# A change to a kernel

A Trainium2 kernel in raw Bass. Each change is traced through the code before it is run; then its result is given, and at the end why.

## The inputs

From the reference program:

~~~python
D_MODEL = 1024
BATCH = 1
SEQ = 256
DEPTH = 2
DEC_BATCH = 8
DEC_SEQ = 8
PAST_LEN = 2048
PAGE_SIZE = 128
POOL_GROUPS = 4
POOL_GROUP_DIM = 128
POOL_WIDTH = POOL_GROUPS * POOL_GROUP_DIM
POOL_WINDOWS = (2, 4, 8, 16)
POOL_BUF = max(POOL_WINDOWS) - 1
POOL_OUT_GROUP = D_MODEL // POOL_GROUPS
CONV_WIDTH = 512
CONV_KERNEL = 31
CONV_BUF = CONV_KERNEL - 1
DN_HEADS = 4
DN_DK = 128
DN_DV = 128
DN_QK = DN_HEADS * DN_DK
DN_V = DN_HEADS * DN_DV
QKV_WIDTH = 2 * DN_QK + DN_V
SHORT_KERNEL = 4
SHORT_BUF = SHORT_KERNEL - 1
CHUNK = 64
N_BRANCH = 3
POOL_OFF = 0
CONV_A_OFF = POOL_OFF + POOL_WIDTH
CONV_B_OFF = CONV_A_OFF + CONV_WIDTH
QKV_OFF = CONV_B_OFF + CONV_WIDTH
Z_OFF = QKV_OFF + QKV_WIDTH
DNA_OFF = Z_OFF + DN_V
DNB_OFF = DNA_OFF + DN_HEADS
GATE_OFF = DNB_OFF + DN_HEADS
IN_COLS = GATE_OFF + N_BRANCH * D_MODEL
D_FF = 2816
N_EXPERTS = 8
TOP_K = 2
D_FF_EXPERT = 1408
N_DENSE = (DEPTH + 1) // 2
N_MOE = DEPTH // 2
DEEPNORM_ALPHA = (2 * DEPTH) ** 0.25
~~~

The reference program's inputs, by name, type and shape:

~~~text
x_prompt: float32 [1, 256, 1024]
x_sample: float32 [8, 8, 1024]
state_pool: float32 [2, 8, 15, 512]
state_conv: float32 [2, 8, 30, 512]
state_qkv_conv: float32 [2, 8, 3, 1536]
state_delta: float32 [2, 8, 4, 128, 128]
w_in: float32 [2, 1024, 6664]
w_pool: float32 [2, 4, 128, 256]
pool_scale: float32 [2, 1024]
w_dw: float32 [2, 31, 512]
b_dw: float32 [2, 512]
conv_ln_g: float32 [2, 512]
conv_ln_b: float32 [2, 512]
w_conv_out: float32 [2, 512, 1024]
w_short: float32 [2, 4, 1536]
a_log: float32 [2, 4]
dt_bias: float32 [2, 4]
dn_norm_g: float32 [2, 128]
w_dn_out: float32 [2, 512, 1024]
w_out: float32 [2, 1024, 1024]
ln1_g: float32 [2, 1024]
ln1_b: float32 [2, 1024]
ffn_wg: float32 [1, 1024, 2816]
ffn_wu: float32 [1, 1024, 2816]
ffn_wd: float32 [1, 2816, 1024]
w_router: float32 [1, 1024, 8]
b_router: float32 [1, 8]
moe_wg: float32 [1, 8, 1024, 1408]
moe_wu: float32 [1, 8, 1024, 1408]
moe_wd: float32 [1, 8, 1408, 1024]
ln2_g: float32 [2, 1024]
ln2_b: float32 [2, 1024]
~~~

## The kernel

This version passes the check below. Parts that the changes do not touch are left out, as marked.

~~~python
import numpy as np
DEPTH, D, SEQ, NSEQ, TS = 2, 1024, 256, 8, 8
T = SEQ + NSEQ * TS
KT = D // 128
H = 4
CK, SK_, PB = 31, 4, 15
CB, SB = CK - 1, SK_ - 1
FT = 11
NE = 8
CAP = 128
ALPHA = (2 * DEPTH) ** 0.25
CHUNK = 64
WINDOWS = (2, 4, 8, 16)
GATE_OFF = 3592
UNIT = 1024
# ... lines 16 to 27 left out
NOUT = 6 + 1 + H
# ... lines 29 to 33 left out
WIN = 72
SCAT = 3
PAR = {}
_at = 0
for _n, _w in (("w_dw", 4 * CK), ("b_dw", 4), ("cg", 4), ("cb", 4), ("w_short", 12 * SK_), ("pscale", 8),
               ("dn_g", 1), ("ln1_g", 8), ("ln1_b", 8), ("ln2_g", 8), ("ln2_b", 8), ("a_log", 4), ("dt", 4)):
    PAR[_n] = (_at, _w)
    _at += _w
# ... lines 42 to 48 stand in the diff
    CON[_n] = (_at, _w)
    _at += _w
NCON = _at
def build(nc, io):
    import concourse.bass as bass
    from concourse import mybir
    from contextlib import ExitStack
    f32, f32r = mybir.dt.float32, mybir.dt.float32r
    ALU, ACT, AX = mybir.AluOpType, mybir.ActivationFunctionType, mybir.AxisListType
    ctx = ExitStack()
    with ctx:
        base = (nc.sbuf_base + 31) // 32 * 32
        def size(shape):
            return (int(np.prod(shape[1:])) * 4 + 31) // 32 * 32
        def lay(at, *plan):
            out = []
            for name, shape, dt in plan:
                assert base + at + size(shape) <= nc.sbuf_usable_end, (name, base + at + size(shape))
                out.append(nc.alloc_sbuf_tensor_at(name, shape, dt, offset=base + at))
# ... lines 68 to 74 stand in the diff
            ("raw", [128, 3, 2, UNIT], f32),
            ("Wh", [128, 3, UNIT], f32r), ("Wl", [128, 3, UNIT], f32r),
            ("wsm", [128, 8 * KT + NE * KT + 64], f32),
            ("sq", [128, 2, T], f32), ("std", [128, T], f32), ("rstd", [128, T], f32),
            ("ab", [128, 3, 8], f32),
            ("sc", [128, 9, 3, 4], f32),
            ("gs", [128, 4, 8], f32),
# ... lines 82 to 88 stand in the diff
        wab = wsm[:, WAB:WRT].rearrange("p (k n) -> p k n", n=8)
        wrt = wsm[:, WRT:BRT].rearrange("p (k n) -> p k n", n=NE)
        brt = wsm[:, BRT:BRT + NE]
        assert WRT + NE * (KT - 1) + WIN <= 8 * KT + NE * KT + 64
        (G, EXT) = lay(TOP, ("G", [128, 24, T], f32))
        (cxp, cxs, pxp, pxs, E1) = lay(EXT, ("cxp", [128, H, CB + SEQ], f32), ("cxs", [128, H, NSEQ, CB + TS], f32),
                                       ("pxp", [128, H, PB + SEQ], f32), ("pxs", [128, H, NSEQ, PB + TS], f32))
        (Ss, E2) = lay(EXT, ("Ss", [128, H, NSEQ, 128], f32))
        (qxp, qxs, qh, qT, kT, vT, Z, S, oT, tp, ts, TEMP) = lay(
            max(E1, E2), ("qxp", [128, 2, SB + SEQ], f32), ("qxs", [128, 2, NSEQ, SB + TS], f32),
            ("qh", [128, 12, NSEQ, SB], f32),
            ("qT", [128, H, T], f32), ("kT", [128, H, T], f32), ("vT", [128, H, T], f32), ("Z", [128, H, T], f32),
            ("S", [128, H, 128], f32), ("oT", [128, H, T], f32),
            ("tp", [128, 12, SB], f32), ("ts", [128, 12, NSEQ, SB], f32))
        (NT, YY, vb, kb, eg, aT, decT, dif, cacc, XX, T1, NN, kd, yb, E3) = lay(
            TEMP, *[(n, [128, H, 128], f32) for n in ("NT", "YY", "vb", "kb", "eg", "aT", "decT")],
            ("dif", [128, H, T], f32),
# ... lines 106 to 112 stand in the diff
        (Mh, Ml, E5) = lay(TEMP, ("Mh", [128, KT, T], f32r), ("Ml", [128, KT, T], f32r))
        (fh, fl, fraw, HT) = lay(TOP, ("fh", [128, 3, FUNIT], f32r), ("fl", [128, 3, FUNIT], f32r),
                                 ("fraw", [128, 5, FUNIT], f32))
        (Hh, Hl, acc, gbc, sg, hf, E6) = lay(HT, ("Hh", [128, FT, T], f32r), ("Hl", [128, FT, T], f32r),
                                             ("acc", [128, KT, T], f32), ("gbc", [128, NE, T], f32),
                                             ("sg", [128, 2, T], f32), ("hf", [128, 2, T], f32))
        (gexp, _) = lay(HT, ("gexp", [128, NE, 128], f32))
        (mraw, mh, ml, sg1, ACC) = lay(TOP, ("mraw", [128, MRAW, FUNIT], f32), ("mh", [128, MS, FUNIT], f32r),
                                       ("ml", [128, MS, FUNIT], f32r), ("sg1", [128, FUNIT], f32))
        assert ACC == HT + 2 * size([128, FT, T])
        (yh0, yl0, yh1, rk, rc, _) = lay(ACC + size([128, KT, T]), ("yh0", [128, D], f32r), ("yl0", [128, D], f32r),
                                         ("yh1", [128, D], f32r), ("rk", [128, 5, 3, NE], f32), ("rc", [128, 2, 3, NE, NE], f32))
        (yl1, _) = lay(SQAT, ("yl1", [128, D], f32r))
        assert size([1, D]) <= size([1, NE * KT + 64]) + size([1, 2, T]) + size([1, T])
        yh, yl = (yh0, yh1), (yl0, yl1)
        (sqx, _) = lay(sum(size(s) for s in ([1, NCON], [1, DEPTH, NPAR], [1, KT, T])), ("sqx", [128, KT, T], f32))
        XS = sum(size(s) for s in ([1, NCON], [1, DEPTH, NPAR], [1, KT, T]))
        (xeh, xel, xth, xtl, hTh, hTl, PT, Pm, E7) = lay(
# ... lines 131 to 134 left out
        assert E7 <= XS + 2 * size([1, KT, T]) + 12 * UNIT * 4
        (xg, xs, _) = lay(XS + size([1, 2, KT, 2 * CAP]) + size([1, KT, 2 * CAP]), ("xg", [128, 3, D], f32), ("xs", [128, 3, D], f32))
        (xf, _) = lay(E7 - size([1, FT, CAP]) - size([1, 2, T]) - size([1, 2, 3, 2, CAP]), ("xf", [128, D], f32))
        x_tok = nc.dram_tensor("x_tok", (T + 1, D), f32).ap()
        PS = [ctx.enter_context(nc.psum_tensor(f"ps{i}", [128, 512], f32)) for i in range(8)]
        def sem(name):
            return ctx.enter_context(nc.semaphore(name))
        def C(name, rows=128):
            o, w = CON[name]
            return con[0:rows, o:o + w]
        def ones(rows=128, n=128):
            return C("ones", rows).broadcast_to([rows, n])
        def picked(i):
            o, _ = CON["pick"]
# ... lines 149 to 154 stand in the diff
        def over(ap, n):
            return ap.unsqueeze(1).broadcast_to([ap.shape[0], n, ap.shape[1]])
        def along(ap, n):
            return ap.unsqueeze(2).broadcast_to([ap.shape[0], ap.shape[1], n])
        xa_in, xb_in, par_in, con_in, qh_in = sem("xa_in"), sem("xb_in"), sem("par_in"), sem("con_in"), sem("qh_in")
        state_in, ss_in, out_done = sem("state_in"), sem("ss_in"), sem("out_done")
        raw_in = [sem(f"raw_in{i}") for i in range(3)]
        w_hi, w_lo, unit_done = sem("w_hi"), sem("w_lo"), sem("unit_done")
        first_in, first_hi, first_lo = sem("first_in"), sem("first_hi"), sem("first_lo")
        evict_act, evict_dve = sem("evict_act"), sem("evict_dve")
        hist_zero, vch, ach = sem("hist_zero"), sem("vch"), sem("ach")
# ... lines 166 to 171 stand in the diff
        ln_std, ln_norm, aff_done, caff_done = sem("ln_std"), sem("ln_norm"), sem("aff_done"), sem("caff_done")
        yp_seen = sem("yp_seen")
        csig, csilu = sem("csig"), sem("csilu")
        split_hi, split_lo = sem("split_hi"), sem("split_lo")
        yp_done, mix_done = sem("yp_done"), sem("mix_done")
        dmm, d_act, d_dve = sem("dmm"), sem("d_act"), sem("d_dve")
# ... lines 178 to 188 left out
        ab_made, ab_moved, rt_made, rt_moved = sem("ab_made"), sem("ab_moved"), sem("rt_made"), sem("rt_moved")
# ... lines 190 to 258 left out
        def shifts(l, w):
            return 16 * l + 8 * (w - 1)
# ... lines 261 to 354 left out
        def _(sp):
# ... lines 356 to 382 left out
            for l in range(DEPTH):
# ... lines 384 to 396 left out
                if l == 0:
                    load_block(l, 1)
                    for dst, src in ((con[:, :], io["con"]), (wrt[:, :, :], io["w_router"]), (brt[:, :], io["b_router"])):
                        sp.dma_start(dst, src).then_inc(con_in, 16)
                for dst, src in ((wab[:, :, :], io["w_ab"][l]), (cxs[:, :, :, :], io["st_conv"][l]),
                                 (pxs[:, :, :, :], io["st_pool"][l])):
                    sp.dma_start(dst, src).then_inc(state_in, 16)
# ... lines 404 to 439 left out
            for m in range(0, KT, 2):
                sp.wait_ge(aff_done, shifts(DEPTH, 1) - KT + m + 2)
# ... lines 442 to 444 left out
        def _(pool):
# ... lines 446 to 453 left out
            def tap(l, i, k):
# ... lines 455 to 459 left out
                pool.tensor_tensor(cacc[:, i, :], cacc[:, i, :], G[:, 20 + n % 4, :], ALU.add).then_inc(tap_added, 1)
            def token_rows():
# ... lines 462 to 464 left out
                for t in range(3):
                    r = rows(t)
                    pool.tensor_tensor(xs[0:r, t, :], xtl[0:r, t, :].bitcast(f32), xth[0:r, t, :].bitcast(f32),
                                       ALU.add).then_inc(tok_sum, 1)
# ... lines 469 to 474 left out
            def fetch(e):
# ... lines 476 to 478 left out
                pool.indirect_dma_start(xg[:, e % 2, :], None, x_tok[:, :],
                                        bass.IndirectOffsetOnAxis(ap=row[:, e:e + 1], axis=0)).then_inc(xg_in[e % 2], 16)
# ... lines 481 to 506 left out
        def _(act):
            steps = [0]
            def link(ins):
                steps[0] += 1
                ins.then_inc(ach, 1)
                act.wait_ge(ach, steps[0])
# ... lines 513 to 526 left out
            def unit(l, u):
# ... lines 528 to 532 left out
                if u < U_AB:
# ... lines 534 to 538 left out
                    if u == 5:
                        act.wait_ge(state_in, 48 * (l + 1))
                        act.wait_ge(par_in, 16)
                        act.wait_ge(con_in, 48)
                    act.activation(qxs[:, u % 2, :, 0:SB], qh[:, u, :, :], ACT.Copy)
                    act.activation(tp[:, u, :], bank[:, SEQ - SB:SEQ], ACT.Copy)
                    act.activation(ts[:, u, :, :], sa[:, :, TS - SB:TS], ACT.Copy).then_inc(tails_done, 1)
                    act.activation(qxp[:, u % 2, SB:], pr, ACT.Copy)
                    act.activation(qxs[:, u % 2, :, SB:], sa, ACT.Copy).then_inc(evict_act, 1)
# ... lines 548 to 581 left out
            def tap(l, i, k):
# ... lines 583 to 592 left out
                ins = act.activation(dst[:, SEQ:T].rearrange("p (b t) -> p b t", b=NSEQ), cxs[:, i, :, k:k + TS], f,
# ... lines 594 to 614 left out
            def ab_part(l, stage):
                if stage == 0:
                    act.wait_ge(ab_made, l + 1)
                    act.activation(std[0:WIN, :], PS[6][0:WIN, 0:T], ACT.Copy).then_inc(ab_moved, 1)
                    return
                act.wait_ge(ab_done, l + 1)
# ... lines 621 to 627 stand in the diff
                act.activation(tmp3[:, 2, 0, :], par[:, l, PAR["a_log"][0]:PAR["a_log"][0] + 4], ACT.Exp).then_inc(ab_act, 1)
                act.activation(sc[:, 1, :, :], ab[:, :, 4:8], ACT.Tanh, scale=0.5).then_inc(ab_act, 1)
            def ln(l, w):
                k, n0 = 8, ln_at(l, w)
# ... lines 632 to 635 left out
                act.activation(warm[:, :], C("ones", 1), ACT.Sqrt)
# ... lines 637 to 642 left out
                if (l, w) == (DEPTH - 1, 2):
                    for m in range(k):
                        act.wait_ge(ln_norm, n0 + m + 1)
                        act.activation(X[:, m, :], X[:, m, :], ACT.Identity, bias=P(l, "ln2_b", m)).then_inc(aff_done, 1)
# ... lines 647 to 654 left out
                for m in range(k):
                    act.wait_ge(ln_norm, n0 + m + 1)
                    act.activation(Xh[:, m, :], X[:, m, :], ACT.Identity, bias=P(l, ("ln1_b", "ln2_b")[w - 1], m))\
# ... lines 658 to 673 left out
            def dsplit(l, i):
# ... lines 675 to 677 left out
                act.activation(dh[:, i, :] if i < 3 else Xh[:, 7, :], dif[:, i, :], ACT.Copy).then_inc(split_hi, 1)
            def csplit(l):
                for m in range(4):
                    act.wait_ge(csilu, l * 4 + m + 1)
                    act.activation(Xh[:, m, :], cacc[:, m, :], ACT.Copy, scale=0.5).then_inc(split_hi, 1)
            def delta(l, t, name):
# ... lines 684 to 698 left out
                elif name == "gc":
# ... lines 700 to 703 left out
                    act.activation(gs[:, :, :], b[:, 16:48].rearrange("p (h n) -> p h n", h=H), ACT.Exp).then_inc(inc, 1)
# ... lines 705 to 725 left out
                elif name == "v":
                    act.activation(vn[0:r, :, :], b[0:r, :].rearrange("p (h n) -> p h n", h=H), ACT.Copy).then_inc(inc, 1)
# ... lines 728 to 739 left out
            def rms(l, h):
                act.wait_ge(o_made, l * 4 + h + 1)
                act.activation(Xh[:, 4 + h, :], oT[:, h, :], ACT.Copy).then_inc(split_hi, 1)
# ... lines 743 to 779 left out
            def router(l):
                act.wait_ge(rt_made, 1)
                act.activation(std[0:WIN, :], PS[6][0:WIN, 0:T], ACT.Copy).then_inc(rt_moved, 1)
# ... lines 783 to 795 left out
            def experts():
# ... lines 797 to 821 left out
                for n in range(MT):
# ... lines 823 to 827 left out
                    if (i == 4 and e == 0) or (i == 7 and e % 2 == 0 and e < NE - 2):
                        p = 0 if i == 4 else e // 2 + 1
                        act.wait_ge(m_gs, p + 1)
                        act.activation(gslot[:, 2 * p:2 * p + 2], PS[3][:, 0:4:2], ACT.Copy).then_inc(m_gsc, 1)
# ... lines 832 to 851 left out
            for m in range(KT):
                if m % 4 == 0:
                    act.wait_ge(xa_in if m < 4 else xb_in, 16)
                act.activation(Xh[:, m, :], X[:, m, :], ACT.Copy).then_inc(split_hi, 1)
                if m % 4 == 3:
                    head(m // 4)
            for l in range(DEPTH):
# ... lines 859 to 887 left out
                else:
                    router(l)
                    experts()
                    with act.If(overflow(act)):
                        act.wait_ge(m_acc, 4 * NE)
                        for m in range(KT):
                            act.activation(Xh[:, m, :], X[:, m, :], ACT.Copy).then_inc(split_hi, 1)
# ... lines 895 to 898 left out
        def _(pe):
# ... lines 900 to 903 left out
            def part(l, u, p):
# ... lines 905 to 922 left out
                elif u == U_YP:
                    for m in (2 * p, 2 * p + 1):
# ... lines 925 to 927 left out
                        xh, xl = (dh[:, p, :], dl[:, p, :]) if p < 3 else (Xh[:, 7, :], Xl[:, 7, :])
# ... lines 929 to 933 left out
                else:
# ... lines 935 to 938 left out
                    for k in (2 * (p % 2), 2 * (p % 2) + 1):
# ... lines 940 to 942 left out
                        ins = mm3(gbank(l, g + m)[:, 0:T], hi[:, c], lo[:, c], Xh[:, k0 + k, :], Xl[:, k0 + k, :],
# ... lines 944 to 946 left out
            def ssq(l, i):
                if (l, i) == (0, 0):
                    pe.wait_ge(con_in, 48)
                pe.wait_ge(sqr_done, l * 8 + i + 1)
# ... lines 951 to 958 stand in the diff
            def by_token(bank, done):
                for t in range(3):
                    ins = pe.transpose(bank[0:rows(t), WIN * t:WIN * t + WIN], std[0:WIN, cols(t)], C("ident", WIN)[:, 0:WIN])
# ... lines 962 to 969 stand in the diff
            def ln(l, w):
                k, n0 = 8, ln_at(l, w)
                if w == 1:
                    pe.wait_ge(*read(l, 2, "s31"))
# ... lines 974 to 977 left out
                pe.matmul(PS[6][:, 0:T], ones(), rstd[:, :], start=True, stop=True).then_inc(ln_sum, 1)
                for m in range(k):
                    pe.wait_ge(ln_sq, n0 + m + 1)
                    pe.matmul(PS[7][:, 0:T], ones(), sqx[:, m, :], start=(m == 0), stop=(m == k - 1))\
                        .then_inc(ln_sqs, 1)
            def delta(l, t, name):
# ... lines 984 to 988 left out
                cum = C("cum_" + p)
                heads = range(H)
# ... lines 991 to 993 left out
                if name == "cm":
                    for m in range(4):
                        pe.wait_ge(*conved(l, m))
                        ins = pe.matmul(b[:, 0:T], ones(), cacc[:, m, :], start=(m == 0), stop=(m == 3))
                elif name == "cv":
                    for m in range(4):
                        pe.wait_ge(ln_sq, ln_at(l, 0) + m + 1)
                        ins = pe.matmul(b[:, 0:T], ones(), sq[:, m % 2, :], start=(m == 0), stop=(m == 3))
                        if m < 3:
                            ins.then_inc(ln_sqs, 1)
                elif name == "rs":
                    for h in heads:
                        pe.wait_ge(rms_sq, l * 4 + h + 1)
                        ins = pe.matmul(b[:, 0:T], picked(h), sq[:, h % 2, :], start=(h == 0), stop=(h == H - 1))
# ... lines 1008 to 1015 stand in the diff
                elif name == "gc":
                    pe.wait_ge(gb_made, l * 3 + t + 1)
                    for at, name_ in ((0, "cum_"), (4, "blk_")):
                        o = CON[name_ + p][0]
                        pe.matmul(b[:, at:at + 4], con[:, o:o + 128], sc[:, 0, t, :], start=True, stop=True)
                    for h in heads:
                        ins = pe.matmul(b[:, 16 + 8 * h:24 + 8 * h], gb[:, h, :], C("ind_" + p), start=True, stop=True)
# ... lines 1023 to 1025 left out
                elif name in ("kt", "vt"):
# ... lines 1027 to 1030 left out
                    for h in heads:
                        ins = pe.transpose(out4(h, r, 128), src[:, h, cs], C("ident"))
# ... lines 1033 to 1039 left out
                elif name == "NT":
                    pe.wait_ge(*read(l, t, "G"))
                    for h in heads:
                        ins = pe.transpose(b[0:r, 128 * h:128 * h + 128], NN[:, h, 0:r], C("ident"))
# ... lines 1044 to 1349 left out
        def _(dve):
# ... lines 1351 to 1355 left out
            def link(ins):
                dve.wait_ge(vch, step(ins))
            def seqs(ap):
                return ap.rearrange("p (b t) -> p b t", b=NSEQ)
            def qconv(l, i):
# ... lines 1361 to 1364 left out
                for k in range(SK_):
                    w = P(l, "w_short", SK_ * i + k)
                    for part in (0, 1):
                        src = qxp[:, s, k:k + SEQ] if part == 0 else qxs[:, s, :, k:k + TS]
                        out = dst[:, 0:SEQ] if part == 0 else seqs(dst[:, SEQ:T])
                        if k:
                            dve.wait_ge(vch, last[part])
                            ins = dve.scalar_tensor_tensor(out=out, in0=src, scalar=w, in1=out, op0=ALU.mult, op1=ALU.add)
# ... lines 1373 to 1379 left out
            def qact(l, i):
# ... lines 1381 to 1383 left out
                dve.scalar_tensor_tensor(out=dst, in0=yb[:, i % 2, :], scalar=1.0, in1=dst, op0=ALU.add, op1=ALU.mult)\
                    .then_inc(qs_done, 1)
            def glu(l, i):
                dve.wait_ge(*evicted(l, U_AB + 2 * i + 1))
                link(dve.scalar_tensor_tensor(out=cxp[:, i, CB:], in0=std[:, 0:SEQ], scalar=1.0, in1=cxp[:, i, CB:],
                                              op0=ALU.add, op1=ALU.mult))
                dve.scalar_tensor_tensor(out=cxs[:, i, :, CB:], in0=seqs(std[:, SEQ:T]), scalar=1.0,
                                         in1=cxs[:, i, :, CB:], op0=ALU.add, op1=ALU.mult).then_inc(glu_done, 1)
            def z_silu(l, i):
                dve.wait_ge(*evicted(l, U_Z + i))
                dve.scalar_tensor_tensor(out=Z[:, i, :], in0=sq[:, i % 2, :], scalar=1.0, in1=Z[:, i, :],
                                         op0=ALU.add, op1=ALU.mult).then_inc(z_done, 1)
# ... lines 1396 to 1413 stand in the diff
                d, levels = dif[:, i, :], WINDOWS[i].bit_length() - 1
                src = pxp[:, i, :] if part == 0 else pxs[:, i, :, :]
                def at(ap, a, b):
                    return ap[:, a:b] if part == 0 else ap[:, :, a:b]
                bufs = [pw[:, q, :] if part == 0 else pw[:, q, 0:NSEQ * n].rearrange("p (b t) -> p b t", b=NSEQ)
# ... lines 1419 to 1426 left out
                if s < levels:
                    lo, cur = 2 ** (s + 1) - 1, bufs[(s - 1) % 2] if s else src
                    ins = dve.tensor_tensor(at(bufs[s % 2], lo, n), at(cur, lo, n), at(cur, lo - 2 ** s, n - 2 ** s), ALU.add)
                elif s == levels:
                    out = d[:, 0:SEQ] if part == 0 else seqs(d[:, SEQ:T])
                    ins = dve.scalar_tensor_tensor(out=out, in0=at(whole_sum, PB, n), scalar=1.0 / w, in1=at(src, PB, n),
                                                   op0=ALU.mult, op1=ALU.subtract)
# ... lines 1434 to 1436 left out
                else:
                    ins = dve.tensor_tensor(d[:, 0:16], spare, src[:, PB:PB + 16], ALU.subtract)
# ... lines 1439 to 1442 left out
            def frest(e, i):
                w = UNIT if i < 2 * FT else FUNIT
                dve.wait_ge(f_hi, e * FU + (i + 1))
                dve.tensor_tensor(fl[:, i % 3, 0:w], fraw[:, i % 5, 0:w],
                                  fh[:, i % 3, 0:w].bitcast(f32), ALU.subtract).then_inc(f_lo, 1)
            def ln(l, w):
# ... lines 1449 to 1451 left out
                for m in range(k):
# ... lines 1453 to 1456 left out
                    dve.scalar_tensor_tensor(out=src[:, m, :], in0=PS[6][:, 0:T], scalar=-1.0 / (128 * k), in1=src[:, m, :],
                                             op0=ALU.mult, op1=ALU.add).then_inc(ln_cent, 1)
# ... lines 1459 to 1468 left out
                def shifted(m):
                    dve.wait_ge(ln_norm, n0 + m + 1)
                    dve.tensor_scalar(X[:, m, :], X[:, m, :], P(l, bias, m), None, ALU.add).then_inc(aff_done, 1)
                def rest(m):
                    dve.wait_ge(split_hi, split(l, "x1" if w == 1 else "x2", m))
                    dve.scalar_tensor_tensor(out=Xl[:, m, :], in0=X[:, m, :], scalar=P(l, bias, m),
                                             in1=Xh[:, m, :].bitcast(f32), op0=ALU.add, op1=ALU.subtract).then_inc(split_lo, 1)
# ... lines 1476 to 1498 left out
            def acc_start(l):
                dve.wait_ge(aff_done, shifts(l, 2))
                dve.tensor_scalar(acc[:, :, :], X[:, :, :], ALPHA, None, ALU.mult).then_inc(acc_init, 1)
            def cnorm(l, stage):
                n0 = ln_at(l, 0)
                if stage == 0:
                    dve.wait_ge(*read(l, 2, "cv"))
                    dve.wait_ge(ln_cent, n0 + 4)
                    link(dve.reciprocal(rstd[:, :], std[:, :]))
                    for m in range(4):
                        dve.tensor_tensor(cacc[:, m, :], cacc[:, m, :], rstd[:, :], ALU.mult).then_inc(ln_norm, 1)
                if stage == 3:
                    for m in range(4):
                        dve.wait_ge(csig, l * 4 + m + 1)
                        dve.scalar_tensor_tensor(out=cacc[:, m, :], in0=sq[:, m % 2, :], scalar=1.0, in1=cacc[:, m, :],
                                                 op0=ALU.add, op1=ALU.mult).then_inc(csilu, 1)
            def dsplit(l, i):
                dve.wait_ge(split_hi, split(l, "d", i))
                lo, hi = (dl[:, i, :], dh[:, i, :]) if i < 3 else (Xl[:, 7, :], Xh[:, 7, :])
                dve.tensor_tensor(lo, dif[:, i, :], hi.bitcast(f32), ALU.subtract).then_inc(split_lo, 1)
            def csplit(l):
                for m in range(4):
                    dve.wait_ge(split_hi, split(l, "c", m))
                    dve.scalar_tensor_tensor(out=Xl[:, m, :], in0=cacc[:, m, :], scalar=0.5,
# ... lines 1523 to 1529 stand in the diff
            def delta(l, t, name):
                j, r = number(l, t, name), rows(t)
                b = dbank(j)
                n4 = {"kt": 128, "vt": 128, "p0": 128, "p1": 128, "s0": 128, "s1": 128}.get(name, r)
                b4 = b[:, 0:4 * n4].rearrange("p (h n) -> p h n", h=H)
# ... lines 1535 to 1540 left out
                def lev(s, n="lev"):
                    o = CON[n][0] + 128 * s
                    return over(con[0:r, o:o + r], H)
# ... lines 1544 to 1549 left out
                elif name == "rs":
                    dve.wait_ge(*read(l, t, "rs"))
                    dve.reciprocal(rstd[:, :], std[:, :]).then_inc(rms_inv, 1)
# ... lines 1553 to 1557 left out
                elif name == "cm":
                    for m in range(4):
                        dve.wait_ge(*conved(l, m))
                        ins = dve.scalar_tensor_tensor(out=cacc[:, m, :], in0=b[:, 0:T], scalar=-1.0 / 512,
                                                       in1=cacc[:, m, :], op0=ALU.mult, op1=ALU.add)
# ... lines 1563 to 1567 left out
                elif name == "gc":
                    dve.wait_ge(*read(l, t, "gc"))
                    dve.tensor_tensor(scal(7), scal(4), scal(3), ALU.subtract).then_inc(dif_made, 1)
# ... lines 1571 to 1590 left out
                    dve.tensor_tensor(XX[0:r, :, 0:r], XX[0:r, :, 0:r], over(C("ident", r)[:, 0:r], H), ALU.add)\
# ... lines 1592 to 1603 left out
                    dve.tensor_tensor(YY[0:r, :, 0:r], YY[0:r, :, 0:r], over(C("ident", r)[:, 0:r], H), ALU.add)\
# ... lines 1605 to 1607 left out
                elif name[0] in "xy":
# ... lines 1609 to 1614 left out
                    dve.tensor_tensor(m[0:r, :, 0:r], m[0:r, :, 0:r], b4[0:r], ALU.add).then_inc(inc, 1)
                elif name in ("p0", "p1"):
                    q = slice(64 * int(name[1]), 64 * int(name[1]) + 64)
                    dve.wait_ge(*read(l, t, "u"))
                    dve.tensor_tensor(vn[q, :, :], uu[q, :, :], b4[q], ALU.subtract).then_inc(inc, 1)
# ... lines 1620 to 1628 left out
                elif name == "p":
                    dve.wait_ge(*read(l, t, "u"))
                    both = b[:, :].rearrange("p (h i a n) -> p h i a n", h=H, i=NSEQ, a=2)
                    at = [a.rearrange("p h (i n) -> p h i n", i=NSEQ) for a in (uu[:, :, 0:r], oT[:, :, cols(t)])]
                    dve.tensor_copy(at[1], both[:, :, :, 1, :])
                    dve.tensor_tensor(at[0], at[0], both[:, :, :, 0, :], ALU.subtract).then_inc(inc, 1)
                elif name == "o":
                    dve.wait_ge(*read(l, t, "p"))
                    dve.tensor_tensor(oT[:, :, cols(t)], oT[:, :, cols(t)], b4, ALU.add).then_inc(inc, 1)
# ... lines 1638 to 1657 left out
            def wrest(n):
                if n >= DEPTH * NU:
                    return
                if n == 0:
                    for c, made, done in ((slice(0, UNIT // 2), first_hi, first_lo), (slice(UNIT // 2, UNIT), w_hi, w_lo)):
                        dve.wait_ge(made, 1)
                        dve.tensor_tensor(Wl[:, 0, c], raw[:, 0, 0, c], Wh[:, 0, c].bitcast(f32), ALU.subtract).then_inc(done, 1)
# ... lines 1665 to 1668 left out
                dve.tensor_tensor(Wl[:, n % 3, :], raw[:, b % 3, u % 2, :],
                                  Wh[:, n % 3, :].bitcast(f32), ALU.subtract).then_inc(w_lo, 1)
            def part(l, u, p):
# ... lines 1672 to 1675 left out
                for m in (2 * p, 2 * p + 1):
                    dve.wait_ge(*evicted(l, FIRST[U_YP] + m))
                    dve.scalar_tensor_tensor(out=G[:, m, :], in0=G[:, m, :], scalar=1.0, in1=yb[:, m % 2, :],
                                             op0=ALU.add, op1=ALU.mult).then_inc(yp_done, 1)
            def branch(l, u, gate0, last_branch):
# ... lines 1681 to 1683 left out
                for i in range(2):
                    g = FIRST[u] + i
                    m = 2 * (u - (U_YD if last_branch else U_YC)) + i
                    dve.scalar_tensor_tensor(out=tt[:, i, :], in0=G[:, gate0 + m, :], scalar=1.0, in1=gbank(l, g)[:, 0:T],
                                             op0=ALU.add, op1=ALU.mult).then_inc(evict_dve, 1)
# ... lines 1689 to 1694 left out
            def mix(l, m):
                dve.wait_ge(split_hi, split(l, "m", m))
                dve.tensor_tensor(Ml[:, m, :], G[:, m, :], Mh[:, m, :].bitcast(f32), ALU.subtract).then_inc(split_lo, 1)
            def unit(l, u):
# ... lines 1699 to 1704 left out
                elif u >= U_WO:
                    m = u - U_WO
                    dve.wait_ge(unit_done, l * NU + u + 1)
                    dve.scalar_tensor_tensor(out=X[:, m, :], in0=X[:, m, :], scalar=2 * ALPHA, in1=gbank(l, FIRST[u])[:, 0:T],
                                             op0=ALU.mult, op1=ALU.add).then_inc(evict_dve, 1)
            def ffn(l):
                lo, hi = e_range(l)
                def rest(e, j):
                    dve.wait_ge(f_hhi, e * FT + (j + 1))
                    dve.tensor_tensor(Hl[:, j, :], hf[:, j % 2, :], Hh[:, j, :].bitcast(f32), ALU.subtract).then_inc(f_hlo, 1)
                def one(e, last):
# ... lines 1716 to 1735 left out
                    for m in range(8):
                        dve.wait_ge(f_done, e * FU + (3 + 2 * FT + m + 1))
                        dve.wait_ge(f_dev, e * 8 + (m + 1))
                        dve.tensor_tensor(acc[:, m, :], acc[:, m, :], PS[(2 * FT + m) % 6][:, 0:T], ALU.add).then_inc(f_dev, 1)
# ... lines 1740 to 1751 left out
            def router(l):
# ... lines 1753 to 1772 left out
                dve.tensor_tensor(ex, lg, mx.broadcast_to([128, 3, NE]), ALU.subtract).then_inc(rt_top, 1)
# ... lines 1774 to 1788 left out
            def mlo(n):
                w = mwidth(n % MN)
                dve.wait_ge(m_hi, n + 1)
                dve.tensor_tensor(ml[:, n % MS, 0:w], mraw[:, n % MRAW, 0:w],
                                  mh[:, n % MS, 0:w].bitcast(f32), ALU.subtract).then_inc(m_lo, 1)
            def experts(l):
                def x_rest(half):
                    for t in range(3):
                        q, s = 3 * half + t, slice(512 * half, 512 * half + 512)
                        dve.wait_ge(xt_act, q + 1)
                        dve.tensor_tensor(xtl[0:rows(t), t, s], PS[q][0:rows(t), :], xth[0:rows(t), t, s].bitcast(f32),
                                          ALU.subtract).then_inc(xt_dve, 1)
# ... lines 1801 to 1805 left out
                def turned(e, n):
                    dve.wait_ge(m_xea, 2 * e + n + 1)
                    own = slice(CAP * (e % 2), CAP * (e % 2) + CAP)
                    dve.tensor_tensor(xel[:, 4 * n:4 * n + 4, own], PS[n if e else 3 + n][:, :].rearrange("p (k n) -> p k n", k=4),
                                      xeh[:, 0, 4 * n:4 * n + 4, own].bitcast(f32), ALU.subtract).then_inc(m_xev, 1)
                def slot_rows(p):
                    dve.wait_ge(m_gsc, p + 1)
                    dve.tensor_copy(row[:, 2 * p:2 * p + 2], PS[3][:, 1:4:2]).then_inc(m_row, 1)
                def y_rest(e):
                    for c in range(2):
                        dve.wait_ge(m_yhi, 2 * e + c + 1)
                        s = slice(512 * c, 512 * c + 512)
                        dve.scalar_tensor_tensor(out=yl[e % 2][:, s], in0=PS[6 + c][:, :], scalar=gslot[:, e:e + 1],
                                                 in1=yh[e % 2][:, s].bitcast(f32), op0=ALU.mult, op1=ALU.subtract).then_inc(m_ylo, 1)
                def add(pair, m):
                    dve.wait_ge(m_sc, 8 * pair + m + 1)
                    dve.tensor_tensor(acc[:, m, :], acc[:, m, :], PS[6 + m % 2][:, 0:T], ALU.add).then_inc(m_acc, 1)
# ... lines 1823 to 1830 left out
                dve.tensor_scalar(flag[:, :], rk[:, 1, 0, 0:1], CAP + 0.5, None, ALU.is_gt).then_inc(flag_made, 1)
# ... lines 1832 to 1836 left out
                for n in range(MT):
# ... lines 1838 to 1855 left out
                    if i == MG + MU - 1:
# ... lines 1857 to 1865 left out
                        for c in range(3):
# ... lines 1867 to 1870 left out
                            dve.tensor_tensor(hTl[:, 4 * c:4 * c + k, :],
                                              PS[3 + c][:, 0:128 * k].rearrange("p (k n) -> p k n", k=k),
                                              hTh[:, 4 * c:4 * c + k, :].bitcast(f32), ALU.subtract).then_inc(m_tlo, 1)
# ... lines 1874 to 1877 left out
                for m in range(8):
                    add(NE // 2 - 1, m)
# ... lines 1880 to 1882 left out
            for m in range(KT):
                dve.wait_ge(split_hi, m + 1)
                dve.tensor_tensor(Xl[:, m, :], X[:, m, :], Xh[:, m, :].bitcast(f32), ALU.subtract).then_inc(split_lo, 1)
# ... lines 1886 to 1888 left out
            for l in range(DEPTH):
                for kind, x in steps_of(l):
                    if kind == "part":
                        part(l, *x)
                    elif kind == "unit":
                        unit(l, x)
                    elif kind == "qconv":
                        qconv(l, x)
                    elif kind == "qact":
# ... lines 1898 to 1903 stand in the diff
                    elif kind == "root":
                        root(l)
                    elif kind == "pool":
                        pool(l, *x)
# ... lines 1908 to 1932 left out
                else:
                    router(l)
                    experts(l)
                    with dve.If(overflow(dve)):
                        dve.wait_ge(asum, 2 * (KT - 1))
                        acc_start(l)
                        for m in range(KT):
                            dve.wait_ge(split_hi, split(l, "x1", m))
                            dve.tensor_tensor(Xl[:, m, :], X[:, m, :], Xh[:, m, :].bitcast(f32), ALU.subtract)\
# ... lines 1942 to 1946 left out
def _constants():
    i, j = np.arange(128)[:, None], np.arange(128)[None, :]
    out = np.zeros((128, NCON), np.float32)
    def put(name, a):
        o, w = CON[name]
# ... lines 1952 to 1958 stand in the diff
        put("cum_" + p, (same & (a <= b)).astype(np.float32))
        put("blk_" + p, same.astype(np.float32))
        put("strict_" + p, (same & (a > b)).astype(np.float32))
        put("ind_" + p, (a // c == np.arange(8)[None]).astype(np.float32))
    lev = [((i >> (s + 1)) == (j >> (s + 1))) & ((i >> s) & 1 == 1) & ((j >> s) & 1 == 0) for s in range(6)]
    put("lev", np.stack(lev, 1).astype(np.float32))
    put("lev0t", lev[0].T.astype(np.float32))
    put("invcnt", np.tile(np.concatenate([1.0 / np.minimum(np.arange(16) + 1, w) for w in WINDOWS]).astype(np.float32), (128, 1)))
    put("upto", (i <= j).astype(np.float32))
    put("tok", i + 128 * np.arange(3)[None, :] + 1)
    put("slot", np.tile(np.arange(1, 129, dtype=np.float32), (128, 1)))
    put("before", np.tile((np.arange(NE)[None, :] < np.arange(NE)[:, None]).astype(np.float32).ravel(), (128, 1)))
    return out
def _tiles(a):
    return np.moveaxis(a.reshape(a.shape[:-1] + (-1, 128)), -1, 0)
def kernel(**inputs):
# ... lines 1975 to 1977 left out
    a = {k: np.asarray(v) for k, v in inputs.items()}
# ... lines 1979 to 1982 left out
    x = np.concatenate([a["x_prompt"][0], a["x_sample"].reshape(-1, D)], 0)
    mix, wab = [], []
    for l in L:
        w = a["w_in"][l]
        pool, ca, cb, qkv, z = w[:, 0:512], w[:, 512:1024], w[:, 1024:1536], w[:, 1536:3072], w[:, 3072:3584]
        ab = np.stack([units(ca), units(cb)], 2).reshape(128, 8, UNIT)
        mix.append(np.concatenate([
            units(qkv), ab, units(pool), units(z), units(w[:, GATE_OFF:]),
# ... lines 1991 to 2047 left out
~~~

## The check

Each version is built for the chip and then run in the instruction-level simulator with its race detector on. The run must end, and the outputs must be finite and agree with the reference within bounds. A version can fail by a data race, a semaphore race, a deadlock, NaN or inf, wrong values, a read of memory that it has not written, or a refusal by the build. The simulator fills memory that was never written with NaN and refuses most reads of bytes that still belong to an earlier tile.

## Change 1, to the kernel above

~~~diff
--- before.py
+++ after.py
@@ -42,7 +42,7 @@
 NPAR = _at
 CON = {}
 _at = 0
-for _n, _w in (("ident", 128), ("ones", 1), ("pick", 15), ("cum_p", 128), ("blk_p", 128), ("strict_p", 128), ("cum_s", 64),
+for _n, _w in (("ident", 128), ("ones", 1), ("pick", 47), ("cum_p", 128), ("blk_p", 128), ("strict_p", 128), ("cum_s", 64),
                ("blk_s", 64), ("strict_s", 64), ("ind_p", 8), ("ind_s", 8), ("lev", 6 * 128), ("lev0t", 128),
                ("invcnt", 64), ("before", 64),
                ("upto", 128), ("slot", 128), ("tok", 3)):
@@ -68,7 +68,7 @@
                 at += size(shape)
             return out + [at]
         (con, par, X, Xh, Xl, raw, Wh, Wl, wsm, sq, std, rstd, ab, sc, gs, tmp3, gate, posm,
-         gslot, flag, warm, row, TOP) = lay(
+         gslot, flag, warm, row, two, TOP) = lay(
             0, ("con", [128, NCON], f32), ("par", [128, DEPTH, NPAR], f32),
             ("X", [128, KT, T], f32),
             ("Xh", [128, KT, T], f32r), ("Xl", [128, KT, T], f32r),
@@ -82,7 +82,7 @@
             ("tmp3", [128, 3, 3, 4], f32),
             ("gate", [128, 3, NE + 1], f32), ("posm", [128, 3, NE + 1], f32),
             ("gslot", [128, NE], f32), ("flag", [128, 1], mybir.dt.int32), ("warm", [1, 1], f32),
-            ("row", [128, NE], mybir.dt.int32))
+            ("row", [128, NE], mybir.dt.int32), ("two", [128, 8], f32r))
         SQAT = sum(size(s) for s in ([1, NCON], [1, DEPTH, NPAR], [1, KT, T], [1, KT, T], [1, KT, T], [1, 3, 2, UNIT],
                                      [1, 3, UNIT], [1, 3, UNIT], [1, KT, 8]))
         WAB, WRT, BRT = 0, 8 * KT, 8 * KT + NE * KT
@@ -106,7 +106,10 @@
             ("cacc", [128, H, T], f32), *[(n, [128, H, 128], f32) for n in ("XX", "T1", "NN", "kd")],
             ("yb", [128, 2, T], f32))
         gb, dec, uu, wT, vn, tt = XX, YY, XX, T1, NN, yb
+        (wpair, _) = lay(TEMP, ("wpair", [128, 16 * (KT - 1) + WIN], f32r))
+        (npair, _) = lay(TEMP - size([1, 12, NSEQ, SB]) - size([1, 12, SB]) - size([1, H, T]), ("npair", [128, T], f32r))
         (vblk, _) = lay(E3 - size([1, 2, T]) - 4 * size([1, H, 128]), ("vblk", [128, NSEQ, 128], f32))
+        wcols = wpair[:, 0:16 * KT].rearrange("p (k a n) -> p k a n", a=2, n=8)
         (pw, _) = lay(max(E1, E2), ("pw", [128, 2, PB + SEQ], f32))
         (dh, _) = lay(max(E1, E2), ("dh", [128, 3, T], f32r))
         (dl, _) = lay(TEMP + 7 * size([1, H, 128]), ("dl", [128, 3, T], f32r))
@@ -149,6 +152,8 @@
             return con[:, o + 7 - i:o + 135 - i]
         def spread(i):
             return C("ident")[:, i:i + 1].broadcast_to([128, 128])
+        def both(i):
+            return two[:, i:i + 1].broadcast_to([128, 128])
         def P(l, name, i=0):
             o, _ = PAR[name]
             return par[:, l, o + i:o + i + 1]
@@ -166,6 +171,7 @@
         qc_done, qt_done, qs_done, sqr_done = sem("qc_done"), sem("qt_done"), sem("qs_done"), sem("sqr_done")
         ssq_done, nrm_root, nrm_inv = sem("ssq_done"), sem("nrm_root"), sem("nrm_inv")
         tails_done = sem("tails_done")
+        two_made, wpair_made, npair_made = sem("two_made"), sem("wpair_made"), sem("npair_made")
         ab_done, ab_copied, ab_act, ab_dve = sem("ab_done"), sem("ab_copied"), sem("ab_act"), sem("ab_dve")
         glu_done, tap_made, tap_added, z_done, d_made = sem("glu_done"), sem("tap_made"), sem("tap_added"), sem("z_done"), sem("d_made")
         ln_sum, ln_cent, ln_sq, ln_sqs = sem("ln_sum"), sem("ln_cent"), sem("ln_sq"), sem("ln_sqs")
@@ -621,7 +627,7 @@
                 for t in range(3):
                     ins = act.activation(ab[0:rows(t), t, :], PS[7][0:rows(t), WIN * t:WIN * t + 8], ACT.Copy)
                 ins.then_inc(ab_copied, 1)
-                act.wait_ge(ab_dve, 2 * l + 1)
+                act.wait_ge(ab_dve, 3 * l + 2)
                 link(act.activation(tmp3[:, 1, :, :], tmp3[:, 0, :, :], ACT.Abs))
                 link(act.activation(tmp3[:, 1, :, :], tmp3[:, 1, :, :], ACT.Exp, scale=-1.0))
                 act.activation(tmp3[:, 1, :, :], tmp3[:, 1, :, :], ACT.Ln, bias=1.0).then_inc(ab_act, 1)
@@ -951,8 +957,7 @@
                 pe.matmul(PS[4][:, 0:T], picked(i), sq[:, i % 2, :], start=(i == 0), stop=(i == 7)).then_inc(ssq_done, 1)
             def eight(at, bank, x_ready, made):
                 for k in range(KT):
-                    if x_ready:
-                        pe.wait_ge(aff_done, x_ready + k + 1)
+                    pe.wait_ge(aff_done, x_ready + k + 1)
                     ins = pe.matmul(bank[0:WIN, 0:T], wsm[:, at + 8 * k:at + 8 * k + WIN], X[:, k, :], start=(k == 0),
                                     stop=(k == KT - 1))
                 ins.then_inc(made, 1)
@@ -962,8 +967,12 @@
                 ins.then_inc(done, 1)
             def ab_part(l, stage):
                 if stage == 0:
-                    pe.wait_ge(state_in, 48 * (l + 1))
-                    eight(WAB, PS[6], shifts(l, 1) - KT if l else 0, ab_made)
+                    pe.wait_ge(wpair_made, l + 1)
+                    for k in range(KT):
+                        w = wpair[:, 16 * k:16 * k + WIN]
+                        pe.matmul(PS[6][0:WIN, 0:T], w, Xl[:, k, :], start=(k == 0), stop=False)
+                        ins = pe.matmul(PS[6][0:WIN, 0:T], w, Xh[:, k, :], start=False, stop=(k == KT - 1))
+                    ins.then_inc(ab_made, 1)
                 else:
                     pe.wait_ge(ab_moved, l + 1)
                     by_token(PS[7], ab_done)
@@ -1008,8 +1017,8 @@
                         if h < 2:
                             ins.then_inc(rms_sum, 1)
                 elif name[0] == "n":
-                    pe.wait_ge(nrm_inv, l + 1)
-                    ins = pe.matmul(b[:, 0:T], spread(int(name[1])), rstd[:, :], start=True, stop=True)
+                    pe.wait_ge(npair_made, l + 1)
+                    ins = pe.matmul(b[:, 0:T], both(int(name[1])), npair[:, :], start=True, stop=True)
                 elif name[0] == "b":
                     pe.wait_ge(rms_inv, l + 1)
                     ins = pe.matmul(b[:, 0:T], spread(int(name[1])), rstd[:, :], start=True, stop=True)
@@ -1396,18 +1405,37 @@
             def ab_part(l):
                 a = PAR["dt"][0]
                 dve.wait_ge(ab_copied, l + 1)
+                low = PS[7][:, 0:3 * WIN].rearrange("p (t n) -> p t n", t=3)[:, :, 8:16]
+                dve.tensor_tensor(ab[:, 0:2, :], ab[:, 0:2, :], low[:, 0:2, :], ALU.add)
+                dve.tensor_tensor(ab[0:64, 2, :], ab[0:64, 2, :], low[0:64, 2, :], ALU.add).then_inc(ab_dve, 1)
+                dve.wait_ge(ab_dve, 3 * l + 1)
                 dve.tensor_tensor(tmp3[:, 0, :, :], ab[:, :, 0:4], over(par[:, l, a:a + 4], 3), ALU.add).then_inc(ab_dve, 1)
                 dve.wait_ge(ab_act, 3 * l + 3)
-                dve.wait_ge(ab_dve, 2 * l + 1)
+                dve.wait_ge(ab_dve, 3 * l + 2)
                 link(dve.scalar_tensor_tensor(out=tmp3[:, 1, :, :], in0=tmp3[:, 0, :, :], scalar=0.0, in1=tmp3[:, 1, :, :],
                                               op0=ALU.max, op1=ALU.add))
                 link(dve.scalar_tensor_tensor(out=sc[:, 0, :, :], in0=tmp3[:, 1, :, :], scalar=-1.0,
                                               in1=over(tmp3[:, 2, 0, :], 3), op0=ALU.mult, op1=ALU.mult))
                 link(dve.tensor_scalar(sc[:, 1, :, :], sc[:, 1, :, :], 0.5, 0.5, ALU.mult, ALU.add))
                 dve.tensor_scalar(sc[:, 2, :, :], sc[:, 1, :, :], 0.5, None, ALU.mult).then_inc(ab_dve, 1)
+            def weight_pairs(l):
+                dve.wait_ge(state_in, 48 * (l + 1))
+                if l:
+                    dve.wait_ge(ab_made, l)
+                else:
+                    dve.wait_ge(con_in, 48)
+                    dve.tensor_tensor(two[:, :], C("ident")[:, 0:8], C("ident")[:, 32:40], ALU.add).then_inc(two_made, 1)
+                dve.memset(wpair[:, 16 * KT:].bitcast(f32), 0.0)
+                link(dve.tensor_copy(wcols[:, :, 0, :], wab[:, :, :]))
+                dve.tensor_tensor(wcols[:, :, 1, :], wab[:, :, :], wcols[:, :, 0, :].bitcast(f32), ALU.subtract)\
+                    .then_inc(wpair_made, 1)
             def root(l):
                 dve.wait_ge(nrm_root, l + 1)
                 dve.reciprocal(rstd[:, :], std[:, :]).then_inc(nrm_inv, 1)
+                dve.wait_ge(nrm_inv, l + 1)
+                link(dve.tensor_copy(npair[:, :], rstd[:, :]))
+                dve.tensor_tensor(npair[32:40, :], rstd[32:40, :], npair[32:40, :].bitcast(f32), ALU.subtract)\
+                    .then_inc(npair_made, 1)
             summed = [0]
             def pool(l, i, part, s):
                 w, n = WINDOWS[i], PB + (SEQ if part == 0 else TS)
@@ -1523,7 +1551,7 @@
                                              in1=Xh[:, m, :].bitcast(f32), op0=ALU.mult, op1=ALU.subtract)\
                         .then_inc(split_lo, 1)
             def decays_along(l, t):
-                dve.wait_ge(ab_dve, 2 * l + 2)
+                dve.wait_ge(ab_dve, 3 * l + 3)
                 if t:
                     dve.wait_ge(*read(l, t - 1, "p1"))
                 dve.tensor_copy(gb[:, :, :], along(sc[:, 0, t, :], 128)).then_inc(gb_made, 1)
@@ -1898,6 +1926,8 @@
                         qact(l, x)
                     elif kind == "glu":
                         glu(l, x)
+                    elif (kind, x) == ("ab", 0):
+                        weight_pairs(l)
                     elif (kind, x) == ("ab", 1):
                         ab_part(l)
                         decays_along(l, 0)
@@ -1952,7 +1982,7 @@
         out[:a.shape[0], o:o + w] = a.reshape(a.shape[0], w)
     put("ident", (i == j).astype(np.float32))
     put("ones", np.ones((128, 1), np.float32))
-    put("pick", np.tile((np.arange(15) == 7).astype(np.float32), (128, 1)))
+    put("pick", np.tile((np.arange(47) % 32 == 7).astype(np.float32), (128, 1)))
     for p, n, c in (("p", 128, CHUNK), ("s", 64, TS)):
         a, b = i[:n], j[:, :n]
         same = a // c == b // c
~~~

### Trace

1. The hunks, in order.
- `("pick", 47)`: NCON grows by 32 words; every later constant moves.
- `two` [128, 8] f32r is added at the end of the fixed block.
- `wpair` [128, 184] f32r is laid at TEMP, `npair` [128, 320] f32r lower; `wcols` views `wpair`.
- `both(i)` broadcasts a column of `two`.
- Semaphores `two_made`, `wpair_made`, `npair_made` are added.
- ACT `ab_part`: the wait becomes `ab_dve >= 3 * l + 2`.
- PE `eight`: the `aff_done` wait becomes unconditional.
- PE `ab_part`: 16 f32r matmuls into PS[6] replace `eight`.
- PE `n*`: `npair` and `both` replace `rstd` and `spread`.
- DVE `ab_part` adds PS[7] columns 8:16 of each token block to `ab`; `weight_pairs` is new; `root` makes `npair`.
- `decays_along` waits for 3l+3; the dispatch gains `("ab", 0)`; `_constants` puts ones at pick columns 7 and 39.

2. `picked(i)` reads `con[:, o + 7 - i:o + 135 - i]`. The ones fall at stationary columns i and i+32. For i=0 pick covers columns 0..39, for i=7 columns 0..46. Row 32+r under another i reads pick column 39+(r-i), between 32 and 46, which is one only for r=i. So rows 0..7 and 32..39 of PS[4] hold the same eight sums, by the same products.

3. Rows 8..31 of PS[4] are now exactly zero. Before, row 8 under i=0 read the first column of `cum_p`, so its sum was positive in general. Could `dve.reciprocal(rstd[:, :], std[:, :])` then give inf, and inf times a zero of `two` NaN? The line that forms `std` is left out. For "rs", the earlier code already had rows 4..7 at zero (pick columns 8..14) and multiplied all 128 rows by `spread`, so that root must add an epsilon. The norm root's epsilon is not printed; this stays a small risk.

4. `root`: the reciprocal increments `nrm_inv`, `dve.wait_ge(nrm_inv, l + 1)` follows, then `link(dve.tensor_copy(npair, rstd))`, then rows 32:40 become `rstd - npair`. Both inputs start at partition 32, so they share a quadrant, and `link` closes the read-after-write. `both(i)` has ones in rows i and 32+i: the product is the rounded value plus its residual, because rstd rows i and 32+i agree. PE waits for `npair_made >= l + 1`, 1 then 2.

5. Who owns `npair`'s bytes? In bytes, ts is 1152, tp 160, oT 5120; TEMP minus these is the start of oT. `npair` takes 1280 bytes, exactly `oT[:, 0, :]`. Printed writers of oT are the delta steps "p" and "o", which work on normalised q and k and so follow the n steps by data. The eviction of the n steps is left out. In layer 1 these bytes held layer 0's FFN data, whose PE reads end before DVE's `f_done` waits.

6. `two`: `ident[:, 0:8] + ident[:, 32:40]` runs once at l=0 behind `con_in >= 48` (three DMAs of 16). Nobody waits on `two_made`, but `npair_made` comes later from the same strict-FIFO DVE, so PE's wait covers it.

7. `wpair`: width 16*7+72=184. For k=0 the slice is 0:72, k=3 48:120, k=7 112:184. Columns 0:128 are written by the copy and the subtraction, 128:184 by `memset`; all are written before `wpair_made`. The copy is linked before the subtraction reads it. Row n of PS[6] is the high weight's product, row 8+n the low weight's, each over Xl plus Xh. Rows 16 up are finite leftovers. Only the first matmul has `start=True`, so one group stands in the bank.

8. `wpair` occupies 736 bytes of NT (2048). NT belongs to the delta chain, which needs the decays, and those need ab. In layer 1 DVE waits for `ab_made >= 1`, and the FFN tile there was consumed under `f_done`. The copy's source `wab` is read before `wpair_made`, hence before `ab_made`; the SP guard for its reload is left out, but any guard on PE's ab still covers DVE.

9. PE dropped its `state_in` and `aff_done` waits. `state_in >= 48 * (l + 1)` is now in `weight_pairs`, which precedes `wpair_made`. Xh and Xl need their splits: the old l=0 path had no X wait, so ab must come after a unit that already waited; `steps_of` itself is not printed. `eight` keeps the router, whose call is left out.

10. The ab counts. Per layer `ab_dve` rises by three: the low addition, the tmp3 addition, `sc[:, 2]`. Layer 0: DVE waits for 1, ACT and DVE for 2, `decays_along` for 3. Layer 1: 4, 5, 6. `ab_act` keeps three per layer. ACT's Tanh reads `ab[:, :, 4:8]` after 3l+2, so the low part is in. The additions have one PSUM input each, and the last block uses rows 0:64, as ACT wrote them. The Trainium skill allows VectorE one PSUM tensor input.

11. PS[7] is now read by DVE after `ab_copied`. ACT's copies are finished by then, so these two engines do not collide. Could PE write PS[7] next behind `ab_copied` alone? The skill's PSUM page makes any two engines on one bank and quadrant at once an error. Step "gc" waits for `gb_made`, after the addition. The bank waits in delta (lines 984 to 988) and `dbank` are left out, so an earlier n or cm step on PS[7] cannot be excluded.

12. Space, in bytes. Fixed block: con 2051 words is 8224, par 1888, X/Xh/Xl 30720, raw 24576, Wh and Wl 24576, wsm 768, sq/std/rstd 5120, ab/sc/gs/tmp3 832, gate and posm 256, five 32-byte tiles 160: TOP is 97120. TEMP is TOP+80336=177456, E3 is 212784. FUNIT is not printed; with 11*128=1408 as the down-projection width suggests, E6 is 97120+61952+53760=212832. The skill gives about 208 KiB, 212992, so about 160 bytes remain for `base`, whose value is not shown. Growth is 160 bytes. The fit is tight but not refuted.

13. Legality: f32r stationaries of 72 columns and a step-0 broadcast are new, as is the bitcast memset in `wpair`. The Trainium skill does not say that any is refused; its notes show f32r matmuls with fewer columns than 128 running.

14. Weighing: no printed line fails. Residual faults, in order met: a refusal over the last bytes or over f32r producers, the zero rows of `std`, the PS[7] reuse. The riskiest new access is the DVE read of PS[7]; on the printed path "gc" is closed by `pe.wait_ge(gb_made, l * 3 + t + 1)`. The counts are renumbered consistently and every new byte has a writer before its reader, so the forecast is a pass.

Verdict before the run: it passes the check (chance of passing: 68 in 100).

### Result

The version passed the check. It also gave the right result on a Trainium2 chip.

## Why change 1 passed

A near version failed with a data race:

~~~text
RaceCondition: Single-core race (core 0)
WRITE(YY_90) without proper synchronization with prior op READ(npair_104) which is PE instruction #400, but this WRITE is only synchronized with PE instructions through #373.
Prior Instruction I-6402 :  PE Matmult wait:S[npair_made]>=1 out=[dt.float32@ps4_set:[[512, 128], [1, 320]]] in=[dt.float32r@npair_104_set:[[320, 128], [1, 320]], dt.float32r@two_71_set+6:[[8, 128], [0, 128]]] start_tensor_calc=True stop_tensor_calc=True tile_size=(128, 128) tile_position=(0, 0)  update:S[dmm]++1
[cut]
~~~

From that version to this one:

~~~diff
--- before.py
+++ after.py
@@ -108,5 +108,5 @@
         gb, dec, uu, wT, vn, tt = XX, YY, XX, T1, NN, yb
         (wpair, _) = lay(TEMP, ("wpair", [128, 16 * (KT - 1) + WIN], f32r))
-        (npair, _) = lay(TEMP + size([1, H, 128]), ("npair", [128, T], f32r))
+        (npair, _) = lay(TEMP - size([1, 12, NSEQ, SB]) - size([1, 12, SB]) - size([1, H, T]), ("npair", [128, T], f32r))
         (vblk, _) = lay(E3 - size([1, 2, T]) - 4 * size([1, H, 128]), ("vblk", [128, NSEQ, 128], f32))
         wcols = wpair[:, 0:16 * KT].rearrange("p (k a n) -> p k a n", a=2, n=8)
@@ -1425,6 +1425,6 @@
                 else:
                     dve.wait_ge(con_in, 48)
-                    link(dve.memset(wpair[:, 16 * KT:].bitcast(f32), 0.0))
                     dve.tensor_tensor(two[:, :], C("ident")[:, 0:8], C("ident")[:, 32:40], ALU.add).then_inc(two_made, 1)
+                dve.memset(wpair[:, 16 * KT:].bitcast(f32), 0.0)
                 link(dve.tensor_copy(wcols[:, :, 0, :], wab[:, :, :]))
                 dve.tensor_tensor(wcols[:, :, 1, :], wab[:, :, :], wcols[:, :, 0, :].bitcast(f32), ALU.subtract)\
~~~

The place where it could most easily have broken is the home of `npair`, an overlay on bytes that another tile owns. The near version laid it at `TEMP + size([1, H, 128])`, which is exactly `YY`, and `YY` is also `dec` by `gb, dec, uu, wT, vn, tt = XX, YY, XX, T1, NN, yb`.

The message names a PE matmul reading `npair_104` with `two_71_set+6`, so step `n6` through `both(6)`. A write of `YY_90` was synchronized with PE only through #373, before that read, #400. The writing instruction is cut off. Likely it is the decay write to `dec`, which needs the gates and not the normalised q and k.

The passing line subtracts `size([1, 12, NSEQ, SB])`, `size([1, 12, SB])` and `size([1, H, T])` from `TEMP`, which lands on `oT[:, 0, :]`. The second hunk moves the `memset` of `wpair[:, 16 * KT:]` so that it runs in every layer, and takes its `link` off; `wpair` lies in `NT`, so that hunk does not touch `npair` or `YY`. The printed writers of `oT`, steps "p" and "o", stand behind `read(l, t, "u")` or `read(l, t, "p")`, deep in a chain that, likely, needs the n steps' results.

The rule comes from the code's aliasing and the skill: engines run in parallel, and unsynchronized access to the same memory is a hazard. The message shows the checker enforcing it. The chip also gave the right result for the passing version.

The trace in hindsight. Step 5 decided it: it found `npair` on `oT[:, 0, :]` and tied the printed writers to the n steps by data. It rested on left-out evictions, and other `oT` writers may be left out too. Step 14 ranked the PS[7] read as riskiest; the near run shows the `npair` overlay was where a fault lay.

Step 12 is false: "TEMP is TOP+80336=177456, E3 is 212784". `pxp` is 4336 bytes, padded to 4352, so TEMP is TOP+80352=177472 and E3 is 212800. The larger E6, 212832, rests on a guessed FUNIT.

Steps 3, 9 and 11 rested on left-out lines (the root's epsilon, the place of ab, the bank waits). The pass, with the chip's right result, settles those doubts for this version.

To carry over. When a change lays a new operand over bytes of an existing tile, list every alias of that tile and check that its next writer waits for the new operand's last reader on the other engine. A writer that depends on the reader's result gives that order; an early, independent writer does not.
